# A change to a kernel

A Trainium2 kernel in raw Bass. Each change is traced through the code before it is run; then its result is given, and at the end why.

## The inputs

From the reference program:

~~~python
D_MODEL = 2048
BATCH = 1
SEQ = 256
DEPTH = 2
HEAD_DIM = 128
N_ATTN_HEADS = D_MODEL // (2 * HEAD_DIM)
N_CONV_GROUPS = D_MODEL // (2 * HEAD_DIM)
D_ATTN = N_ATTN_HEADS * HEAD_DIM
D_CONV = N_CONV_GROUPS * HEAD_DIM
D_MIX = D_ATTN + D_CONV
D_IN = 3 * D_ATTN + 3 * D_CONV
SPLIT_POINTS = (D_ATTN, 2 * D_ATTN, 3 * D_ATTN, 3 * D_ATTN + D_CONV, 3 * D_ATTN + 2 * D_CONV)
D_FF = 4 * D_MODEL
CONV_WIDTH = 3
DILATED_CONFIGS = ((128, 1), (512, 4), (2048, 16))
BAND_BLOCK = 128
ROPE_THETA = 10000.0
DEEPNORM_ALPHA = (2 * DEPTH) ** 0.25
DEEPNORM_BETA = (8 * DEPTH) ** -0.25
MOD_SCALE = 0.1
LN_EPS = 1e-5
RMS_EPS = 1e-6
NEG_INF = -1e30
kernel_name = "hymba_dilated_attn_shortconv_deepnorm_adaln"
_drawn_inputs = setup_inputs
def setup_inputs(seed: int = 0) -> dict:
    key = jax.random.key(seed)
    ks = jax.random.split(key, 16)
    f32 = jnp.float32
    col_scale = jnp.ones((D_IN,), f32).at[2 * D_ATTN:3 * D_ATTN].set(DEEPNORM_BETA)
    return {
        "x": jax.random.normal(ks[0], (BATCH, SEQ, D_MODEL), f32),
        "c": jax.random.normal(ks[1], (BATCH, D_MODEL), f32),
        "w_in": jax.random.normal(ks[2], (DEPTH, D_MODEL, D_IN), f32) * (D_MODEL ** -0.5) * col_scale,
        "conv_w": jax.random.normal(ks[3], (DEPTH, CONV_WIDTH, D_CONV), f32) * (CONV_WIDTH ** -0.5),
        "mix_norm_g": 1.0 + 0.02 * jax.random.normal(ks[4], (DEPTH, D_MIX), f32),
        "w_out": jax.random.normal(ks[5], (DEPTH, D_MIX, D_MODEL), f32) * (D_MIX ** -0.5) * DEEPNORM_BETA,
        "w_mod": jax.random.normal(ks[6], (DEPTH, D_MODEL, 6 * D_MODEL), f32) * (D_MODEL ** -0.5) * MOD_SCALE,
        "b_mod": 0.01 * jax.random.normal(ks[7], (DEPTH, 6 * D_MODEL), f32),
        "ln1_g": 1.0 + 0.02 * jax.random.normal(ks[8], (DEPTH, D_MODEL), f32),
        "ln1_b": 0.01 * jax.random.normal(ks[9], (DEPTH, D_MODEL), f32),
        "w_ff1": jax.random.normal(ks[10], (DEPTH, D_MODEL, D_FF), f32) * (D_MODEL ** -0.5) * DEEPNORM_BETA,
        "w_ff2": jax.random.normal(ks[11], (DEPTH, D_FF, D_MODEL), f32) * (D_FF ** -0.5) * DEEPNORM_BETA,
        "ln2_g": 1.0 + 0.02 * jax.random.normal(ks[12], (DEPTH, D_MODEL), f32),
        "ln2_b": 0.01 * jax.random.normal(ks[13], (DEPTH, D_MODEL), f32),
    }
def setup_inputs(seed=0):
    import zlib
    import numpy as np
    out = dict(_drawn_inputs(seed))
    spreads = {}
    factors = {'mix_norm_g': 5.493, 'ln1_b': 3.199, 'ln2_b': 3.284}
    for name, (base, spread) in spreads.items():
        noise = np.random.default_rng([zlib.crc32(name.encode()), seed]).standard_normal(out[name].shape)
        drawn = base * np.exp(spread * noise) if base else spread * noise
        out[name] = __import__('jax').numpy.asarray(drawn.astype(out[name].dtype))
    for name, factor in factors.items():
        out[name] = (out[name] * factor).astype(out[name].dtype)
    return out
~~~

## The kernel

This version passes the check below. Parts that the changes do not touch are left out, as marked.

~~~python
from contextlib import ExitStack
import numpy as np
import concourse.bass as bass
from concourse import mybir
F32 = mybir.dt.float32
F32R = mybir.dt.float32r
ALU = mybir.AluOpType
ACT = mybir.ActivationFunctionType
AX_X = mybir.AxisListType.X
P = 128
D = 2048
SEQ = 256
T = SEQ // P
DEPTH = 2
HEADS = 8
FF = 4 * D
# ... lines 17 to 19 left out
KC = D // P
GK = 2
GROUPS = KC // GK
NCOL = 512
GW = GK * NCOL
AHEAD = 4
RAW = 4
MODS = 4
U_IN = (6 * D // 2) // NCOL
U_OUT = D // NCOL
U_MIX = U_IN + U_OUT
BLOCKS = FF // D
U_LAYER = U_MIX + 2 * BLOCKS * (D // NCOL)
SLAB = 1024
# ... lines 34 to 46 stand in the diff
HEAD_AT = [[[27 + 2 * h for h in range(4)], [44 + 2 * h for h in range(4)]],
           [[20 + 2 * h for h in range(4)], [44 + 2 * h for h in range(4)]]]
O_AT = [[43, 59], [35, 59]]
Z_AT = [66, 90]
# ... lines 51 to 64 stand in the diff
def start_order(p):
    q, i = divmod(p, START_LABELS)
    return i // GK, GK * q + i % GK
def transpose_jobs():
    at, n = {}, 0
    def add(name, count):
        nonlocal n
        at[name] = n
        n += count
    for layer in range(DEPTH):
        modded = layer < DEPTH - 1
        if layer == 0:
            for q in range(START_SLABS):
                add(("start turn", 2 * q), 1)
                add(("start", q), 1)
# ... lines 80 to 106 stand in the diff
    JOB = transpose_jobs()
    ctx = ExitStack()
    with ctx:
        def sb(name, shape, dt=F32):
            return ctx.enter_context(nc.sbuf_tensor(name, shape, dt))
        def sem(name):
            return ctx.enter_context(nc.semaphore(name))
# ... lines 114 to 116 left out
        u_hi = sb("u_hi", [P, KC, SEQ], F32R)
        u_lo = sb("u_lo", [P, KC, SEQ], F32R)
        m_hi = sb("m_hi", [P, KC, SEQ], F32R)
        m_lo = sb("m_lo", [P, KC, SEQ], F32R)
        xt = sb("xt", [P, T, D])
        gate = sb("gate", [P, D])
        mod_raw = sb("mod_raw", [P, MODS, SLAB])
        mod_acc = sb("mod_acc", [P, 2, SLAB])
        utmp = sb("utmp", [P, 2, 2 * SEQ])
        Z = sb("Z", [P, 8200])
        start_raw = Z[:, 0:8 * SLAB].rearrange("p (s n) -> p s n", n=SLAB)
        hid = Z[:, 1024:2048].rearrange("p (t n) -> p t n", t=T)
        lngb = Z[:, 4096:8192].rearrange("p (s a n) -> p s a n", s=4, a=2)
        acc = Z[:, 4096:8192].rearrange("p (t n) -> p t n", t=T)
        S = Z[:, 0:768].rearrange("p (s n) -> p s n", s=2)
        PT = Z[:, 768:1536].rearrange("p (s n) -> p s n", s=2)
        rtmp = Z[:, 1536:2048]
        A = Z[:, 2048:3072].rearrange("p (t n) -> p t n", t=T)
        B = Z[:, 3072:4096].rearrange("p (t n) -> p t n", t=T)
# ... lines 136 to 141 left out
        idn = sb("idn", [P, P])
# ... lines 143 to 149 left out
        mod_col = sb("mod_col", [P, SLABS * SC])
        mod_b = sb("mod_b", [P, SLABS * SC])
# ... lines 152 to 171 left out
        banks = [ctx.enter_context(nc.psum_tensor(f"bank{i}", [P, NCOL], F32)) for i in range(8)]
        pacc = [banks[0:2], banks[2:4]]
        tb = banks[4:6]
        sbank, obank = banks[6], banks[7]
        small_in = sem("small_in")
        x_in = [sem(f"x_in{q}") for q in range(START_SLABS)]
        raw_in = [sem(f"raw_in{j}") for j in range(RAW)]
        start_in = [sem(f"start_in{j}") for j in range(8)]
        mod_in = [sem(f"mod_in{j}") for j in range(MODS)]
        gate_in = sem("gate_in")
        gb_in = [sem(f"gb_in{j}") for j in range(4)]
        hi_ready = sem("hi_ready")
        lo_ready = sem("lo_ready")
        pair_used = sem("pair_used")
# ... lines 186 to 189 left out
        acc_read = [sem(f"acc_read{i}") for i in range(2)]
        t_done = sem("t_done")
        t_read = [sem(f"t_read{i}") for i in range(2)]
# ... lines 193 to 212 left out
        hid_ready = sem("hid_ready")
# ... lines 214 to 217 left out
        block = ctx.enter_context(nc.Block())
# ... lines 219 to 226 stand in the diff
        def _(sp):
            small = [(idn[:], ident), (cs[:], cos), (sn[:], sin), (msk[:], mask), (mod_b[:], b_mod),
                     (mixg[:], mix_g), (cw[:], conv_w), (cc_in[:], cond_c), (lnc[:], ln_cols)]
            for dst, src in small:
                sp.dma_start(dst, src).then_inc(small_in, 16)
# ... lines 232 to 285 left out
        def _(act):
            step = [0]
            def sync(ins):
                ins.then_inc(act_step, 1)
                step[0] += 1
                act.wait_ge(act_step, step[0])
# ... lines 292 to 296 left out
            def ahead(unit, j):
                prepare(unit + (j + AHEAD) // GROUPS, (j + AHEAD) % GROUPS)
            def split(n, slot, job, bank, dst, chunk, affine=None):
                wait_job(act, job)
                if affine is None:
                    act.wait_ge(split_ready, n - 1)
                    nc.scalar.activation(utmp[:, slot, :], tb[bank][:], ACT.Copy).then_inc(t_read[bank], 1)
                else:
                    if not (isinstance(n, int) and n < 2):
                        act.wait_ge(split_ready, n - 1)
                    for c in range(2):
                        scale, bias = affine(chunk + c)
                        ins = nc.scalar.activation(utmp[:, slot, c * SEQ:(c + 1) * SEQ],
                                                   tb[bank][:, c * SEQ:(c + 1) * SEQ], ACT.Identity,
                                                   bias=bias, scale=scale)
                    ins.then_inc(t_read[bank], 1)
            def split_high(read, slot, bank, dst, chunk):
                act.wait_ge(t_read[bank], read)
                nc.scalar.activation(dst[:, chunk:chunk + 2, :], utmp[:, slot, :], ACT.Copy).then_inc(split_hi, 1)
# ... lines 316 to 328 left out
            def load_gate_bias(row):
                act.dma_start(gate[:], b_rows[row:row + 1, :].to_broadcast([P, D])).then_inc(gate_in, 16)
            def normalise(fill, s):
                if s == 0:
                    act.wait_ge(norm_ready, fill)
                sl = xt[:, 0, s * NCOL:(s + 1) * NCOL]
                nc.scalar.activation(sl, sl, ACT.Identity, bias=nmu[:, 0:1], scale=rst[:, 0:1]).then_inc(xhat_ready, 1)
            def deviation(n):
                act.wait_ge(var_ready, n + 1)
                nc.scalar.activation(sd[:], ve[:], ACT.Sqrt).then_inc(sd_ready, 1)
# ... lines 339 to 346 stand in the diff
                normalise(fill, 2)
                fill_job(fill, 2)
                fill_job(fill, 3)
                for j in range(GROUPS):
# ... lines 351 to 356 left out
                    side(j)
            def start_fill(q):
# ... lines 359 to 371 stand in the diff
                def side(u, j):
# ... lines 373 to 459 left out
                for u in range(U_MIX):
                    if u == 0 and layer:
                        fill_unit(2 * layer, base, lambda j: side(0, j))
                    else:
                        for j in range(GROUPS):
                            ahead(base + u, j)
                            side(u, j)
# ... lines 467 to 519 stand in the diff
            nc.scalar.activation(nsn[:], sn[:], ACT.Copy, scale=-1.0).then_inc(cond_exp, 1)
            for j in range(AHEAD):
# ... lines 522 to 531 left out
        def _(dve):
            step = [0]
            def sync(ins):
                ins.then_inc(dve_step, 1)
                step[0] += 1
                dve.wait_ge(dve_step, step[0])
# ... lines 538 to 541 left out
            def ahead(unit, j):
                prepare(unit + (j + AHEAD) // GROUPS, (j + AHEAD) % GROUPS)
            def mod_step(n, k, par, src, arrived, count):
                dve.wait_ge(arrived, count[1])
                a = mod_acc[:, par, :]
                if k == 0:
                    ins = nc.vector.tensor_scalar(a, src, cond[:, 0:1], None, ALU.mult)
                else:
                    dve.wait_ge(mod_used, count[0])
# ... lines 551 to 572 stand in the diff
                    job = job0 + i
                    wait_job(dve, job)
                    sl = slice(half * SLAB + i * NCOL, half * SLAB + (i + 1) * NCOL)
                    nc.vector.scalar_tensor_tensor(out=gate[:, sl], in0=tb[job % 2][:], scalar=1.0, in1=gate[:, sl],
                                                   op0=ALU.add, op1=ALU.add).then_inc(t_read[job % 2], 1)
            def split_low(n, src, hi, lo, chunk):
                dve.wait_ge(split_hi, n + 1)
                nc.vector.tensor_tensor(lo[:, chunk:chunk + 2, :], src, hi[:, chunk:chunk + 2, :].bitcast(F32),
                                        ALU.subtract).then_inc(split_ready, 1)
            def utmp_pair(slot):
                return utmp[:, slot, :].rearrange("p (c n) -> p c n", c=2)
# ... lines 584 to 586 left out
            def root(n, width):
# ... lines 588 to 591 left out
                sync(nc.vector.scalar_tensor_tensor(out=nt[:, w], in0=nt[:, w], scalar=-0.5, in1=ve[:, w],
# ... lines 593 to 606 stand in the diff
                nc.vector.scalar_tensor_tensor(out=nmu[:], in0=mv[:, :, 0], scalar=-1.0, in1=rst[:, 0:T],
                                               op0=ALU.mult, op1=ALU.mult).then_inc(norm_ready, 1)
# ... lines 609 to 620 left out
            def gain(fill, s):
# ... lines 622 to 626 left out
                sl = slice(s * NCOL, (s + 1) * NCOL)
                for t in range(T):
                    ins = nc.vector.tensor_tensor(xt[:, t, sl], xt[:, t, sl], lngb[:, s, 0, :], ALU.mult)
                sync(ins)
# ... lines 631 to 638 stand in the diff
                for i in range(4):
                    fill_low(fill, i)
                for j in range(GROUPS):
                    ahead(unit, j)
# ... lines 643 to 651 stand in the diff
            def start_mods(n, k0, count):
                for k in range(k0, k0 + count):
                    q = n * KC + k
# ... lines 655 to 661 stand in the diff
                nc.vector.tensor_scalar(u_scale[:, sl], mod_col[:, q * SC + 4:(q + 1) * SC], 1.0, None,
                                        ALU.add).then_inc(start_ready, 1)
# ... lines 664 to 676 left out
            def residual(unit, par, s, alpha):
                dve.wait_ge(pair_used, 8 * unit + 8)
                sl = slice(s * NCOL, (s + 1) * NCOL)
                for t in range(T):
                    pr = pacc[par][t]
                    ins = nc.vector.tensor_tensor(pr[:], pr[:], gate[:, sl], ALU.mult)
                sync(ins)
                for t in range(T):
                    ins = nc.vector.scalar_tensor_tensor(out=xt[:, t, sl], in0=xt[:, t, sl], scalar=alpha,
                                                         in1=pacc[par][t][:], op0=ALU.mult, op1=ALU.add)
                ins.then_inc(acc_read[par], 1)
                dve.wait_ge(acc_read[par], unit // 2 + 1)
                for t in range(T):
                    ins = nc.vector.bn_stats(stats[:, t, s, :], xt[:, t, sl])
                sync(ins)
            def mixer(layer):
# ... lines 693 to 707 stand in the diff
# ... lines 708 to 753 left out
                        if p == R_AT[g]:
                            for i in range(2):
# ... lines 756 to 763 left out
                                ins.then_inc(t_read[job % 2], 1)
                            for i in range(2):
                                n = SPLITS * layer + 12 + 2 * g + i
# ... lines 767 to 773 stand in the diff
                def rotate(p, u):
                    dve.wait_ge(pair_used, 8 * base + p + 1)
# ... lines 776 to 824 left out
                for u in range(U_MIX):
                    if u == 0 and layer:
                        fill_unit(2 * layer, base, lambda j: side(0, j))
                    else:
                        for j in range(GROUPS):
# ... lines 830 to 835 left out
                            ahead(base + u, j)
# ... lines 837 to 897 stand in the diff
                if s == 0:
                    u = U_LAYER * layer + U_MIX + 8 * (BLOCKS - 1)
                    dve.wait_ge(acc_read[(u - 1) % 2], (u - 1) // 2 + 1)
                for t in range(T):
                    ins = nc.vector.tensor_tensor(acc[:, t, sl], acc[:, t, sl], gate[:, sl], ALU.mult)
                sync(ins)
                for t in range(T):
                    ins = nc.vector.scalar_tensor_tensor(out=xt[:, t, sl], in0=xt[:, t, sl], scalar=ALPHA,
                                                         in1=acc[:, t, sl], op0=ALU.mult, op1=ALU.add)
                sync(ins)
            nc.vector.memset(ones[:], 1.0).then_inc(ones_ready, 1)
            nc.vector.memset(ve[:], 1.0).then_inc(ones_ready, 1)
            nc.vector.memset(zero[:], 0.0).then_inc(ones_ready, 1)
# ... lines 911 to 926 left out
            dve.wait_ge(norm_ready, 2 * DEPTH)
            for s in range(4):
                normalise(s)
# ... lines 930 to 943 stand in the diff
# ... lines 944 to 946 left out
                    for t in range(T):
                        o = acc_pair[t][:]
                        tok = slice(t * P, (t + 1) * P)
                        nc.tensor.matmul(o, hi[:, k, tok], wh, start=(k == 0), stop=False)
# ... lines 951 to 991 stand in the diff
                ins.then_inc(t_done, 1)
            def start_fill(q):
                pe.wait_ge(x_in[q], 16)
                for i in range(2):
# ... lines 996 to 1002 stand in the diff
                    unit, j = start_order(p)
# ... lines 1004 to 1016 left out
            def fill_unit(fill, unit, side):
                fill_slice(fill, 0)
                fill_slice(fill, 1)
# ... lines 1020 to 1041 stand in the diff
                            pe.wait_ge(rope_ready, 4 * layer + 2 * g + which + 1)
                            for i in range(2):
                                src = B if (layer, g, which) == (0, 0, 1) else A
# ... lines 1045 to 1111 left out
                        if p == R_AT[g]:
                            pe.wait_ge(rms_ready, 2 * layer + g + 1)
                            for i in range(2):
# ... lines 1115 to 1121 left out
                                ins.then_inc(t_done, 1)
                if layer == 0:
                    start_units(side)
                for u in range(START_UNITS if layer == 0 else 0, U_MIX):
# ... lines 1126 to 1177 stand in the diff
                mixer(layer)
# ... lines 1179 to 1195 left out
def kernel(x, c, w_in, conv_w, mix_norm_g, w_out, w_mod, b_mod, ln1_g, ln1_b, w_ff1, w_ff2, ln2_g, ln2_b):
# ... lines 1197 to 1202 left out
    w_mod, b_mod = np.array(w_mod), np.array(b_mod)
    cols = np.arange(2 * D).reshape(2, START_SLABS, NCOL).transpose(1, 0, 2).reshape(-1)
# ... lines 1205 to 1210 left out
    arrays = {
# ... lines 1212 to 1216 left out
        "w_ff1": _groups(np.asarray(w_ff1)),
# ... lines 1218 to 1224 stand in the diff
        "ln2_g": np.asarray(ln2_g), "ln2_b": np.asarray(ln2_b),
# ... lines 1226 to 1237 left out
~~~

## The check

Each version is built for the chip and then run in the instruction-level simulator with its race detector on. The run must end, and the outputs must be finite and agree with the reference within bounds. A version can fail by a data race, a semaphore race, a deadlock, NaN or inf, wrong values, a read of memory that it has not written, or a refusal by the build. The simulator fills memory that was never written with NaN and refuses most reads of bytes that still belong to an earlier tile.

## Change 1, to the kernel above

~~~diff
--- before.py
+++ after.py
@@ -34,13 +34,27 @@
 SC = SLAB // P
 SLABS = DEPTH * 6 * D // SLAB
 START_SLABS = 2 * D // SLAB
-MIX_SLABS = 6
-MIX_MOD_AT = [([17] * 4 + [p for p in range(18, 8 * 16) if p % 8 != 7])[:MIX_SLABS * KC],
-              [8 * u + j for u in range(1, 16) for j in range(7) if j != 3 or u >= 9][:MIX_SLABS * KC]]
-FF_MOD_AT = (1, 3, 4, 6)
+MIX_SLABS = (6, 4)
+FF_SLABS = (8, 2)
+MIXER_AT = [8 * U_LAYER * layer for layer in range(DEPTH)]
+FF_AT = [8 * (U_LAYER * layer + U_MIX) for layer in range(DEPTH)]
+FF_UNITS = 8 * BLOCKS
+def mod_positions():
+    mixer0 = ([17] * 4 + [p for p in range(18, 8 * U_MIX) if p % 8 != 7])[:MIX_SLABS[0] * KC]
+    ff0 = sorted([8 * w + j for w in range(1, FF_UNITS - 1) for j in (1, 3, 4, 6)]
+                 + [8 * w + 7 for w in (1, 2, 3, 9, 10, 11, 17, 18)])
+    mixer1 = sorted([8 * u + j for u in range(1, 15) for j in (0, 2, 4, 6) if u + j > 1]
+                    + [8 * u + 1 for u in (1, 2, 3, 4, 9, 10, 11, 12, 13)])
+    ff1 = sorted([8 * w + 4 for w in range(1, 25)] + [8 * w + 1 for w in range(1, 9)])
+    out = []
+    for base, count, local in ((MIXER_AT[0], MIX_SLABS[0], mixer0), (FF_AT[0], FF_SLABS[0], ff0),
+                               (MIXER_AT[1], MIX_SLABS[1], mixer1), (FF_AT[1], FF_SLABS[1], ff1)):
+        assert len(local) == count * KC
+        out += [base + p for p in local]
+    return out
+MOD_AT = mod_positions()
 SPLITS = 56
-LOOP_H = (0, 2, 4, 6)
-MOD_LAYER = MIX_SLABS + 8
+HID_J = 2
 QK_END = [[(19, 21), (31, 39)], [(7, 15), (31, 39)]]
 Q_AT = [[22, 34], [10, 34]]
 K_AT = [[25, 42], [18, 42]]
@@ -51,14 +65,25 @@
 B_AT = [72, 96]
 SSQ_AT = [74, 98]
 R_AT = [76, 100]
-def taken(layer):
-    return set(Q_AT[layer] + K_AT[layer] + O_AT[layer] + Z_AT + B_AT + R_AT
-               + [start + 3 for g in range(2) for start in HEAD_AT[layer][g]])
-RED_AT = [[min(p for p in range(MIX_MOD_AT[layer][KC * (i + 1) - 1] + 2, 8 * U_MIX) if p not in taken(layer))
-           for i in range(MIX_SLABS - 1)] for layer in range(DEPTH)]
-def gate_half(layer, i):
-    first = 0 if layer == 0 else 4
-    return i - first if i - first in (0, 1) else None
+TAKEN = set()
+for _layer in range(DEPTH):
+    TAKEN |= {MIXER_AT[_layer] + _p
+              for _p in (Q_AT[_layer] + K_AT[_layer] + O_AT[_layer] + Z_AT + B_AT + R_AT
+                         + [_start + 3 for _g in range(2) for _start in HEAD_AT[_layer][_g]])}
+    TAKEN |= {FF_AT[_layer] + 8 * _w + HID_J for _w in range(FF_UNITS) if 1 <= _w % 8 <= 4}
+GATE_SLABS = {12 * layer + 6 * part + 4 + half: (2 * layer + part, half)
+              for layer in range(DEPTH) for part in range(2) for half in range(2)}
+RED_NOT_BEFORE = {16: MIXER_AT[1] + 8, 17: MIXER_AT[1] + 12}
+def red_positions():
+    out = {}
+    for i in range(SLABS - START_SLABS):
+        n = START_SLABS + i
+        p = max(MOD_AT[KC * (i + 1) - 1] + 2, RED_NOT_BEFORE.get(n, 0))
+        while p in TAKEN or p in out:
+            p += 1
+        out[p] = n
+    return out
+RED_AT = red_positions()
 START_UNITS = 3
 START_LABELS = GK * START_UNITS
 START_LAST = START_LABELS * START_SLABS - START_LABELS - 1
@@ -80,27 +105,23 @@
                 add(("start turn", 2 * q + 1), 1)
         else:
             add(("fill", 2 * layer), 8)
-            add(("rows", 2 * layer), 4)
         side = []
         for g in range(2):
             side += [(Q_AT[layer][g], g, 0, "q", 2, g), (K_AT[layer][g], g, 1, "k", 2, g)]
             side += [(HEAD_AT[layer][g][h] + 3, g, 2, "p", 1, 4 * g + h) for h in range(4)]
             side += [(O_AT[layer][g], g, 3, "o", 2, g), (Z_AT[g], g, 4, "z", 2, g), (B_AT[g], g, 5, "b", 2, g),
                      (R_AT[g], g, 6, "r", 2, g)]
-        side += [(p, -1, 0, "red", 2 if layer == 0 and i < 2 else 1, i) for i, p in enumerate(RED_AT[layer])
-                 if not (layer and gate_half(layer, i) is not None)]
+        first, last = MIXER_AT[layer], FF_AT[layer]
+        side += [(p - first, -1, 0, "red", 2 if n in GATE_SLABS else 1, n) for p, n in RED_AT.items()
+                 if first <= p < last]
         for _, _, _, name, count, i in sorted(side):
-            add((name, layer, i), count)
-        if modded:
-            add(("red", layer, 5), 1)
+            add((name, i) if name == "red" else (name, layer, i), count)
         add(("fill", 2 * layer + 1), 8)
-        if not modded:
-            add(("rows", 2 * layer + 1), 4)
-        add(("loop", layer), 3 * (8 + 2 * modded))
-        add(("last h0", layer), 2)
-        if modded:
-            add(("last gate", layer), 4)
-        add(("last h1", layer), 6)
+        side = [(8 * (8 * block + s + 1) + HID_J, "hid", 2, (block, s)) for block in range(BLOCKS) for s in range(4)]
+        side += [(p - last, "red", 2 if n in GATE_SLABS else 1, n) for p, n in RED_AT.items()
+                 if last <= p < last + 8 * FF_UNITS]
+        for _, name, count, i in sorted(side):
+            add((name, i) if name == "red" else (name, layer) + i, count)
     return at
 def build(nc, x, cond_c, ln_cols, w_in, w_out, w_ff1, w_ff2, w_mod, b_mod, b_rows, conv_w, mix_g, ln1_g, ln1_b,
           ln2_g, ln2_b, cos, sin, mask, ident, out):
@@ -219,8 +240,6 @@
         start_acc = [pacc[1], [sbank, obank], pacc[0]]
         def norm_index(fill):
             return 6 * ((fill - 1) // 2) + (4 if fill % 2 else 5)
-        def at(b, per, const):
-            return const if b is None else b * per + const
         def wait_job(eng, n):
             eng.wait_ge(t_done, n + 1)
         @block.sync
@@ -339,8 +358,7 @@
             def fill_unit(fill, unit, side):
                 deviation(norm_index(fill))
                 normalise(fill, 0)
-                if fill >= 2:
-                    load_gate_bias(fill - 1)
+                load_gate_bias(fill)
                 normalise(fill, 1)
                 fill_job(fill, 0)
                 fill_job(fill, 1)
@@ -359,13 +377,13 @@
                 act.wait_ge(start_ready, q + 1)
                 fill_job(0, 2 * q)
                 fill_job(0, 2 * q + 1)
-            def relu_square(b, u0):
+            def relu_square(u0):
                 par = u0 % 2
-                act.wait_ge(pair_used, at(b, 64, 8 * u0 + 8))
+                act.wait_ge(pair_used, 8 * u0 + 8)
                 for t in range(T):
                     ins = nc.scalar.activation(hid[:, t, :], pacc[par][t][:], ACT.Relu)
                 ins.then_inc(acc_read[par], 1)
-                act.wait_ge(acc_read[par], at(b, 4, u0 // 2 + 1))
+                act.wait_ge(acc_read[par], u0 // 2 + 1)
                 nc.scalar.activation(hid[:], hid[:], ACT.Square).then_inc(hid_ready, 1)
             def mixer(layer):
                 base = U_LAYER * layer
@@ -467,53 +485,35 @@
                             q, i = divmod(8 * u + j, START_LABELS)
                             if layer == 0 and q + 1 < START_SLABS and i == START_LABELS - 2:
                                 start_fill(q + 1)
-            def gate_rows(job0):
-                for i in range(4):
-                    job = job0 + i
-                    wait_job(act, job)
-                    nc.scalar.activation(gate[:, i * NCOL:(i + 1) * NCOL], tb[job % 2][:],
-                                         ACT.Identity, bias=1.0).then_inc(t_read[job % 2], 1)
-            def hidden(layer, b, s, block_no, job0):
-                per = 8 + 2 * (layer < DEPTH - 1)
+            def turned(layer, block_no, s):
                 for i in range(2):
-                    n = at(b, 8, SPLITS * layer + 24 + 8 * block_no + 2 * s + i)
-                    bank = (job0 + i) % 2
-                    split(n, i, at(b, per, job0 + i), bank, m_hi, 4 * s + 2 * i)
-                    split_high(at(b, per // 2, (job0 + i) // 2 + 1), i, bank, m_hi, 4 * s + 2 * i)
+                    job = JOB[("hid", layer, block_no, s)] + i
+                    n = SPLITS * layer + 24 + 8 * block_no + 2 * s + i
+                    split(n, i, job, job % 2, m_hi, 4 * s + 2 * i)
+                    split_high(job // 2 + 1, i, job % 2, m_hi, 4 * s + 2 * i)
             def mlp(layer):
                 base = U_LAYER * layer + U_MIX
                 def after_up(j):
                     if j == 7:
-                        relu_square(None, base)
+                        relu_square(base)
                         act.wait_ge(x_ready, 4 * (2 * layer + 1))
                         for t in range(T):
                             nc.scalar.activation(acc[:, t, :], zero[:].to_broadcast([P, D]),
                                                  ACT.Copy).then_inc(acc_zero, 1)
                 fill_unit(2 * layer + 1, base, after_up)
-                with act.Fori(0, BLOCKS - 1) as b:
-                    for v in range(8):
-                        for j in range(GROUPS):
-                            ahead(b * 8 + (base + 1 + v), j)
-                            if v < 4 and j == 2:
-                                hidden(layer, b, v, 0, JOB[("loop", layer)] + LOOP_H[v])
-                        if v in (0, 1, 2, 7):
-                            relu_square(b, base + 1 + v)
-                last = base + 8 * (BLOCKS - 1) + 1
                 final = layer == DEPTH - 1
-                for v in range(7):
+                for w in range(1, FF_UNITS):
+                    block_no, s = divmod(w, 8)
                     for j in range(GROUPS):
-                        if not (final and v == 6 and j + AHEAD >= GROUPS):
-                            ahead(last + v, j)
-                        if v < 4 and j == 2:
-                            job0 = JOB[("last h0", layer)] if v == 0 else JOB[("last h1", layer)] + 2 * (v - 1)
-                            hidden(layer, None, v, BLOCKS - 1, job0)
-                        if not final and v == 0 and j == 5:
-                            gate_rows(JOB[("last gate", layer)])
-                        if v == 4 and j == 0:
+                        if not (final and w == FF_UNITS - 1 and j + AHEAD >= GROUPS):
+                            ahead(base + w, j)
+                        if 1 <= s <= 4 and j == HID_J:
+                            turned(layer, block_no, s - 1)
+                        if w == FF_UNITS - 3 and j == 0:
                             act.wait_ge(split_ready, SPLITS * (layer + 1))
                             load_gb(2 * layer + 2)
-                    if v < 3:
-                        relu_square(None, last + v)
+                    if s < 4:
+                        relu_square(base + w)
             act.wait_ge(small_in, 16 * 9)
             act.wait_ge(ones_ready, 3)
             nc.scalar.activation(cc_e[:], cc_in[:], ACT.Exp, scale=-1.0).then_inc(cond_exp, 1)
@@ -551,22 +551,25 @@
                     ins = nc.vector.scalar_tensor_tensor(out=a, in0=src, scalar=cond[:, k:k + 1], in1=a,
                                                          op0=ALU.mult, op1=ALU.add)
                 ins.then_inc(mod_used, 1)
-            def mod_next(q, loop=None):
-                k, par = q % KC, q // KC % 2
+            def mod_next(q):
                 first = START_SLABS * KC
-                if loop is None:
-                    count = (first + q, 16 * (q // MODS + 1))
-                else:
-                    count = (loop * 32 + (first + q), loop * (16 * 32 // MODS) + 16 * (q // MODS + 1))
-                mod_step(None, k, par, mod_raw[:, q % MODS, :], mod_in[q % MODS], count)
-            def reduced(n, job, bank, loop_n=None):
+                mod_step(None, q % KC, q // KC % 2, mod_raw[:, q % MODS, :], mod_in[q % MODS],
+                         (first + q, 16 * (q // MODS + 1)))
+            def mods(p):
+                for q, at in enumerate(MOD_AT):
+                    if at == p:
+                        mod_next(q)
+            def slab_done(p):
+                n = RED_AT.get(p)
+                if n in GATE_SLABS:
+                    gate_sum(GATE_SLABS[n][1], JOB[("red", n)], GATE_SLABS[n][0] + 1)
+                elif n is not None:
+                    reduced(n, JOB[("red", n)])
+            def reduced(n, job):
                 wait_job(dve, job)
-                if loop_n is None:
-                    cols = slice(n * SC, (n + 1) * SC)
-                    o, b = mod_col[:, cols], mod_b[:, cols]
-                else:
-                    o, b = mod_col[:, bass.ds(loop_n, SC)], mod_b[:, bass.ds(loop_n, SC)]
-                nc.vector.tensor_tensor(o, tb[bank][:, 0:SC], b, ALU.add).then_inc(t_read[bank], 1)
+                cols = slice(n * SC, (n + 1) * SC)
+                nc.vector.tensor_tensor(mod_col[:, cols], tb[job % 2][:, 0:SC], mod_b[:, cols],
+                                        ALU.add).then_inc(t_read[job % 2], 1)
             def gate_sum(half, job0, row):
                 dve.wait_ge(gate_in, 16 * row)
                 for i in range(2):
@@ -593,14 +596,11 @@
                                                     op0=ALU.mult, op1=ALU.mult))
                 return nc.vector.scalar_tensor_tensor(out=rst[:, w], in0=nt[:, w], scalar=1.5, in1=rst[:, w],
                                                       op0=ALU.add, op1=ALU.mult)
-            def statistics(fill, slab=None):
+            def statistics(fill):
                 for t in range(T):
                     ins = nc.vector.bn_aggr(mv[:, t, :], stats[:, t, :, :])
                 sync(ins)
                 nc.vector.tensor_scalar(ve[:, 0:T], mv[:, :, 1], LN_EPS, None, ALU.add).then_inc(var_ready, 1)
-                if slab is not None:
-                    reduced(slab[0], slab[1], slab[1] % 2)
-                    dve.wait_ge(t_read[slab[1] % 2], slab[1] // 2 + 1)
                 if fill < 2 * DEPTH:
                     modulation(fill)
                 sync(root(norm_index(fill), T))
@@ -631,8 +631,8 @@
                 for t in range(T):
                     ins = nc.vector.tensor_tensor(xt[:, t, sl], xt[:, t, sl], lngb[:, s, 1, :], ALU.add)
                 ins.then_inc(x_ready, 1)
-            def fill_unit(fill, unit, side, slab=None):
-                statistics(fill, slab)
+            def fill_unit(fill, unit, side):
+                statistics(fill)
                 dve.wait_ge(norm_ready, fill)
                 for s in range(4):
                     normalise(s)
@@ -643,9 +643,6 @@
                     if j in (1, 4):
                         fill_low(fill, 4 if j == 1 else 6)
                         fill_low(fill, 5 if j == 1 else 7)
-                    if fill >= 2 and j == 5:
-                        gate_sum(0, JOB[("rows", fill)], fill)
-                        gate_sum(1, JOB[("rows", fill)] + 2, fill)
                     if j in (2, 3, 5, 6):
                         gain(fill, (2, 3, 5, 6).index(j))
                     side(j)
@@ -655,7 +652,7 @@
                     mod_step(n, k, n % 2, start_raw[:, q % 8, :], start_in[q % 8], (q, 16 * (q // 8 + 1)))
             def start_scale(q):
                 job = JOB[("start", q)]
-                reduced(q, job, job % 2)
+                reduced(q, job)
                 dve.wait_ge(t_read[job % 2], job // 2 + 1)
                 sh, sl = slice(q * SC, q * SC + 4), slice(4 * q, 4 * q + 4)
                 nc.vector.tensor_copy(u_shift[:, sl], mod_col[:, sh])
@@ -693,15 +690,9 @@
                 base = U_LAYER * layer
                 def side(u, j):
                     p = 8 * u + j
-                    if p in MIX_MOD_AT[layer] and not (layer == 0 and p == START_LAST):
-                        mod_next(MIX_MOD_AT[layer].index(p) + layer * MOD_LAYER * KC)
-                    for i, at in enumerate(RED_AT[layer]):
-                        if p == at and gate_half(layer, i) is None:
-                            n = START_SLABS + layer * MOD_LAYER + i
-                            job = JOB[("red", layer, i)]
-                            reduced(n, job, job % 2)
-                        elif p == at and layer == 0:
-                            gate_sum(i, JOB[("red", layer, i)], 1)
+                    if not (layer == 0 and p == START_LAST):
+                        mods(MIXER_AT[layer] + p)
+                    slab_done(MIXER_AT[layer] + p)
                     for g in range(2):
                         for which in range(2):
                             if p == QK_END[layer][g][which]:
@@ -767,7 +758,7 @@
                                 split_low(n, Y[:, 2 * i:2 * i + 2, :], m_hi, m_lo, 8 + 4 * g + 2 * i)
                     if p == 8 * U_IN:
                         for i in range(2):
-                            job = JOB[("rows", 2)] + 2 + i if layer else JOB[("red", 0, 1)] + i
+                            job = JOB[("red", 12 * layer + 5)] + i
                             dve.wait_ge(t_read[job % 2], job // 2 + 1)
                     if j == 7 and u >= U_IN:
                         residual(base + u, u % 2, u - U_IN, ALPHA)
@@ -837,61 +828,37 @@
                             side(u, j)
             def mlp(layer):
                 base = U_LAYER * layer + U_MIX
-                modded = layer < DEPTH - 1
-                stride = 8 + 2 * modded
-                q0 = (layer * MOD_LAYER + MIX_SLABS) * KC
-                slab0 = START_SLABS + layer * MOD_LAYER + MIX_SLABS
-                fill_unit(2 * layer + 1, base, lambda j: None,
-                          (START_SLABS + layer * MOD_LAYER + 5, JOB[("red", layer, 5)]) if modded else None)
-                loop0 = JOB[("loop", layer)]
-                with dve.Fori(0, BLOCKS - 1) as b:
-                    q = 0
-                    for v in range(8):
-                        unit = b * 8 + (base + 1 + v)
-                        for j in range(GROUPS):
-                            ahead(unit, j)
-                            if modded and j in FF_MOD_AT:
-                                mod_next(q0 + q, loop=b)
-                                q += 1
-                            if v < 4 and j == 2:
-                                for i in range(2):
-                                    n = b * 8 + (SPLITS * layer + 24 + 2 * v + i)
-                                    split_low(n, utmp_pair(i), m_hi, m_lo, 4 * v + 2 * i)
-                            if modded and (v, j) in ((4, 1), (7, 7)):
-                                off = 8 + (v == 7)
-                                reduced(None, b * stride + (loop0 + off), (loop0 + off) % 2,
-                                        loop_n=b * (2 * SC) + (slab0 + (v == 7)) * SC)
-                        if 3 <= v < 7:
-                            par = (v + 1) % 2
-                            s = v - 3
-                            sl = slice(s * NCOL, (s + 1) * NCOL)
-                            dve.wait_ge(pair_used, 8 * unit + 8)
-                            if v == 3:
+                final = layer == DEPTH - 1
+                fill_unit(2 * layer + 1, base, lambda j: None)
+                for w in range(1, FF_UNITS):
+                    block_no, s = divmod(w, 8)
+                    for j in range(GROUPS):
+                        if not (final and w == FF_UNITS - 1 and j + AHEAD >= GROUPS):
+                            ahead(base + w, j)
+                        mods(8 * (base + w) + j)
+                        if 1 <= s <= 4 and j == HID_J:
+                            for i in range(2):
+                                n = SPLITS * layer + 24 + 8 * block_no + 2 * (s - 1) + i
+                                split_low(n, utmp_pair(i), m_hi, m_lo, 4 * (s - 1) + 2 * i)
+                        slab_done(8 * (base + w) + j)
+                        if w in (FF_UNITS - 6, FF_UNITS - 5) and j == 5:
+                            s0 = 2 * (w - (FF_UNITS - 6))
+                            fold(layer, s0)
+                            fold(layer, s0 + 1)
+                    if s >= 4:
+                        par = (base + w) % 2
+                        if block_no == BLOCKS - 1:
+                            residual(base + w, par, s - 4, 1.0)
+                        else:
+                            sl = slice((s - 4) * NCOL, (s - 3) * NCOL)
+                            dve.wait_ge(pair_used, 8 * (base + w) + 8)
+                            if s == 4:
                                 dve.wait_ge(acc_zero, T * (layer + 1))
                             for t in range(T):
                                 ins = nc.vector.tensor_tensor(acc[:, t, sl], pacc[par][t][:], acc[:, t, sl], ALU.add)
                             ins.then_inc(acc_read[par], 1)
-                last = base + 8 * (BLOCKS - 1) + 1
-                final = layer == DEPTH - 1
-                q = q0 + 32 * (BLOCKS - 1)
-                for v in range(7):
-                    for j in range(GROUPS):
-                        if not (final and v == 6 and j + AHEAD >= GROUPS):
-                            ahead(last + v, j)
-                        if modded and (j in FF_MOD_AT or (v < 4 and j == 7)):
-                            mod_next(q)
-                            q += 1
-                        if v < 4 and j == 2:
-                            for i in range(2):
-                                n = 8 * (BLOCKS - 1) + SPLITS * layer + 24 + 2 * v + i
-                                split_low(n, utmp_pair(i), m_hi, m_lo, 4 * v + 2 * i)
-                        if v in (1, 2) and j == 5:
-                            fold(layer, 2 * (v - 1))
-                            fold(layer, 2 * (v - 1) + 1)
-                    if v >= 3:
-                        residual(last + v, (v + 1) % 2, v - 3, 1.0)
             def fold(layer, s):
-                job = (JOB[("rows", 2 * layer + 1)] if layer else JOB[("last gate", layer)]) + s
+                job = JOB[("red", 12 * layer + 10 + s // 2)] + s % 2
                 dve.wait_ge(t_read[job % 2], job // 2 + 1)
                 sl = slice(s * NCOL, (s + 1) * NCOL)
                 par = s % 2
@@ -930,14 +897,10 @@
                 gain(2 * DEPTH, s)
         @block.tensor
         def _(pe):
-            def begin_job(job, bank=None, reads=None):
-                bank = job % 2 if bank is None else bank
-                if reads is None:
-                    reads = job // 2
-                    if reads < 1:
-                        return tb[bank]
-                pe.wait_ge(t_read[bank], reads)
-                return tb[bank]
+            def begin_job(job):
+                if job >= 2:
+                    pe.wait_ge(t_read[job % 2], job // 2)
+                return tb[job % 2]
             def group(label, slot, k0, acc_pair, hi, lo):
                 pe.wait_ge(lo_ready, label + 1)
                 for kk in range(GK):
@@ -951,41 +914,37 @@
                         nc.tensor.matmul(o, lo[:, k, tok], wh, start=False, stop=False)
                         ins = nc.tensor.matmul(o, hi[:, k, tok], wl, start=False, stop=(k == KC - 1))
                 ins.then_inc(pair_used, 1)
-            def unit_groups(b, u0, hi, lo, operand=None, side=None):
-                par = u0 % 2
-                unit = at(b, 8, u0)
+            def unit_groups(unit, hi, lo, operand=None, side=None):
+                par = unit % 2
                 for j in range(GROUPS):
-                    if j == 0 and u0 >= 2:
-                        pe.wait_ge(acc_read[par], at(b, 4, u0 // 2))
+                    if j == 0 and unit >= 2:
+                        pe.wait_ge(acc_read[par], unit // 2)
                     if operand is not None:
                         pe.wait_ge(split_ready, operand + (j + 1))
                     group(8 * unit + j, j % AHEAD, GK * j, pacc[par], hi, lo)
                     if side is not None:
                         side(j)
-            def reduce_slab(par, job, bank=None, reads=None, steps=None):
-                b = begin_job(job, bank, reads)
+            def reduce_slab(par, job, steps):
+                b = begin_job(job)
                 pe.wait_ge(mod_used, steps)
                 for c in range(SC):
                     ins = nc.tensor.matmul(b[:, c:c + 1], mod_acc[:, par, c * P:(c + 1) * P], ones[:, 0:1],
                                            start=True, stop=True)
                 ins.then_inc(t_done, 1)
-            def gate_rows(part, job0, after):
-                pe.wait_ge(t_read[after % 2], after // 2 + 1)
-                for i in range(4):
-                    b = begin_job(job0 + i)
-                    for c in range(4):
-                        col = part * KC + 4 * i + c
-                        ins = nc.tensor.matmul(b[:, c * P:(c + 1) * P], mod_col[:, col:col + 1].to_broadcast([P, P]),
-                                               idn[:], start=True, stop=True)
-                    ins.then_inc(t_done, 1)
             def gate_slab(par, job0, steps):
                 for i in range(2):
                     b = begin_job(job0 + i)
                     pe.wait_ge(mod_used, steps)
                     nc.tensor.matmul(b[:], ones[:, 0:1].to_broadcast([P, P]), mod_acc[:, par, i * NCOL:(i + 1) * NCOL],
                                      start=True, stop=True).then_inc(t_done, 1)
-            def turn(job, src, bank=None, reads=None):
-                b = begin_job(job, bank, reads)
+            def slab_sum(p):
+                n = RED_AT.get(p)
+                if n in GATE_SLABS:
+                    gate_slab(n % 2, JOB[("red", n)], (n + 1) * KC)
+                elif n is not None:
+                    reduce_slab(n % 2, JOB[("red", n)], (n + 1) * KC)
+            def turn(job, src):
+                b = begin_job(job)
                 for c in range(2):
                     for t in range(T):
                         ins = nc.tensor.transpose(b[:, c * SEQ + t * P:c * SEQ + (t + 1) * P], src(c, t), idn[:])
@@ -996,7 +955,7 @@
                     c0 = 4 * q + 2 * i
                     turn(JOB[("start turn", 2 * q + i)], lambda c, t: xt[:, t, (c0 + c) * P:(c0 + c + 1) * P])
                     if i == 0:
-                        reduce_slab(q % 2, JOB[("start", q)], steps=KC * (q + 1))
+                        reduce_slab(q % 2, JOB[("start", q)], KC * (q + 1))
             def start_units(side):
                 start_fill(0)
                 for p in range(START_SLABS * START_LABELS):
@@ -1020,22 +979,13 @@
                 def both(j):
                     if j in (1, 3):
                         fill_slice(fill, 2 if j == 1 else 3)
-                    if fill >= 2 and j == 5:
-                        steps = (START_SLABS + MOD_LAYER + (MIX_SLABS if fill == 3 else 0)) * KC
-                        gate_slab(0, JOB[("rows", fill)], steps)
-                        gate_slab(1, JOB[("rows", fill)] + 2, steps)
                     side(j)
-                unit_groups(None, unit, u_hi, u_lo, operand=fill // 2 * SPLITS + fill % 2 * 16, side=both)
+                unit_groups(unit, u_hi, u_lo, operand=fill // 2 * SPLITS + fill % 2 * 16, side=both)
             def mixer(layer):
                 base = U_LAYER * layer
                 def side(u, j):
                     p = 8 * u + j
-                    for i, at in enumerate(RED_AT[layer]):
-                        done = (START_SLABS + layer * MOD_LAYER + i + 1) * KC
-                        if p == at and gate_half(layer, i) is None:
-                            reduce_slab(i % 2, JOB[("red", layer, i)], steps=done)
-                        elif p == at and layer == 0:
-                            gate_slab(i % 2, JOB[("red", layer, i)], done)
+                    slab_sum(MIXER_AT[layer] + p)
                     for g in range(2):
                         if p in (Q_AT[layer][g], K_AT[layer][g]):
                             name, which = ("q", 0) if p == Q_AT[layer][g] else ("k", 1)
@@ -1126,52 +1076,27 @@
                     if u == 0:
                         fill_unit(2 * layer, base, lambda j: side(0, j))
                     elif u < U_IN:
-                        unit_groups(None, base + u, u_hi, u_lo, side=lambda j: side(u, j))
+                        unit_groups(base + u, u_hi, u_lo, side=lambda j: side(u, j))
                     else:
-                        unit_groups(None, base + u, m_hi, m_lo, side=lambda j: side(u, j),
+                        unit_groups(base + u, m_hi, m_lo, side=lambda j: side(u, j),
                                     operand=SPLITS * layer + 8 if u == U_IN else None)
-                if layer < DEPTH - 1:
-                    reduce_slab(1, JOB[("red", layer, 5)],
-                                steps=(START_SLABS + layer * MOD_LAYER + 6) * KC)
             def mlp(layer):
                 base = U_LAYER * layer + U_MIX
-                modded = layer < DEPTH - 1
-                stride = 8 + 2 * modded
-                steps0 = (START_SLABS + layer * MOD_LAYER + MIX_SLABS) * KC
-                split0 = SPLITS * layer + 24
-                def turn_hidden(unit_index, job, bank=None, reads=None):
-                    pe.wait_ge(hid_ready, unit_index)
-                    for i in range(2):
-                        turn(job + i, lambda c, t: hid[:, t, (2 * i + c) * P:(2 * i + c + 1) * P],
-                             None if bank is None else (bank + i) % 2,
-                             None if reads is None else reads(i))
+                def side(w, j):
+                    block_no, s = divmod(w, 8)
+                    if 1 <= s <= 4 and j == HID_J:
+                        pe.wait_ge(hid_ready, 16 * layer + 4 * block_no + s)
+                        for i in range(2):
+                            turn(JOB[("hid", layer, block_no, s - 1)] + i,
+                                 lambda c, t: hid[:, t, (2 * i + c) * P:(2 * i + c + 1) * P])
+                    slab_sum(8 * (base + w) + j)
                 fill_unit(2 * layer + 1, base, lambda j: None)
-                loop0 = JOB[("loop", layer)]
-                with pe.Fori(0, BLOCKS - 1) as b:
-                    for v in range(8):
-                        def side(j, v=v):
-                            if v < 4 and j == 2:
-                                turn_hidden(b * 4 + (16 * layer + v + 1), b * stride + (loop0 + 2 * v),
-                                            bank=(loop0 + 2 * v) % 2,
-                                            reads=lambda i: b * (stride // 2) + (loop0 + 2 * v + i) // 2)
-                            if modded and (v, j) in ((4, 1), (7, 7)):
-                                off = 8 + (v == 7)
-                                reduce_slab(int(v == 7), b * stride + (loop0 + off), bank=(loop0 + off) % 2,
-                                            reads=b * (stride // 2) + (loop0 + off) // 2,
-                                            steps=b * 32 + (steps0 + KC * (1 + (v == 7))))
-                        up = v in (0, 1, 2, 7)
-                        unit_groups(b, base + 1 + v, u_hi if up else m_hi, u_lo if up else m_lo,
-                                    operand=b * 8 + split0 if v == 3 else None, side=side)
-                last = base + 8 * (BLOCKS - 1) + 1
-                for v in range(7):
-                    def side(j, v=v):
-                        if v < 4 and j == 2:
-                            turn_hidden(16 * layer + 4 * (BLOCKS - 1) + v + 1,
-                                        JOB[("last h0", layer)] if v == 0 else JOB[("last h1", layer)] + 2 * (v - 1))
-                        if modded and v == 0 and j == 5:
-                            gate_rows(6 * layer + 5, JOB[("last gate", layer)], loop0 + 9)
-                    unit_groups(None, last + v, u_hi if v < 3 else m_hi, u_lo if v < 3 else m_lo,
-                                operand=split0 + 8 * (BLOCKS - 1) if v == 3 else None, side=side)
+                for w in range(1, FF_UNITS):
+                    block_no, s = divmod(w, 8)
+                    up = s < 4
+                    unit_groups(base + w, u_hi if up else m_hi, u_lo if up else m_lo,
+                                operand=SPLITS * layer + 24 + 8 * block_no if s == 4 else None,
+                                side=lambda j: side(w, j))
             pe.wait_ge(ones_ready, 3)
             pe.wait_ge(small_in, 16 * 9)
             for layer in range(DEPTH):
@@ -1218,7 +1143,7 @@
         "w_ff2": _groups(np.asarray(w_ff2)),
         "w_mod": wm.reshape(-1, P, SLAB),
         "b_mod": b_mod.reshape(SLABS * SC, P).T,
-        "b_rows": b_mod.reshape(DEPTH, 2, 3, D)[:, :, 2].reshape(DEPTH * 2, D)[[0, 2, 3]],
+        "b_rows": b_mod.reshape(DEPTH, 2, 3, D)[:, :, 2].reshape(DEPTH * 2, D),
         "conv_w": np.asarray(conv_w).reshape(DEPTH * 3 * 8, P).T,
         "mix_g": np.asarray(mix_norm_g).reshape(DEPTH * KC, P).T,
         "ln1_g": np.asarray(ln1_g), "ln1_b": np.asarray(ln1_b),
~~~

### Trace

1. The hunks, in diff order.
 - Constants: `MOD_AT`, `TAKEN` and `RED_AT` become global label positions.
 - `transpose_jobs`: "rows", "loop" and "last" jobs give way to "hid" and "red" jobs.
 - `at` is removed, and `load_gate_bias(fill)` now runs for every fill unit.
 - ACT: `relu_square` and `turned` use plain numbers, the `Fori` is unrolled, and `gate_rows` is gone.
 - DVE: `mod_next`, `mods`, `slab_done`, `reduced`, `statistics`, the mixer side, `mlp` and `fold` change. They touch `mod_acc`, `mod_col`, `gate`, `tb` and `t_read`.
 - PE: `begin_job`, `unit_groups`, `reduce_slab`, `slab_sum` and `mlp` change.
 - `b_rows` keeps all four rows.

2. Sizes. U_IN=12, U_MIX=16, U_LAYER=48, FF_UNITS=32, KC=16, SLABS=24, START_SLABS=4. So `MIXER_AT`=[0,384] and `FF_AT`=[128,512]. The asserts ask for 96, 128, 64 and 32 entries.
 - mixer0 is cut to 96 and ends at 122.
 - ff0 has 30·4+8=128.
 - mixer1 has 14·4−1+9=64.
 - ff1 has 24+8=32.
 All four hold, and 20 slabs equal 24−4.

3. Does a k=0 write to `mod_acc[:, par]` reach a slab that PE has not summed? `mod_step` waits only for the load when k is 0. The order must come from DVE having passed `wait_job` for slab n−2. Mixer 0 by hand:
 - slab 4 ends at 30, 32 is taken, red 33
 - slab 5 ends at 49, 51 is taken, red 52
 - slab 6 starts at 50, ends at 67, red 69
 - slab 7 starts at 68, red 87
 - slab 8 starts at 86, red 106
 - slab 9 starts at 105, ends at 122, red 124
 Every start is later than the red two slabs back (50>33, 68>52, 86>69, 105>87).

4. The same in FF 0, relative to 128.
 - slab 10 ends at 33, 34 is not tried, red 35
 - slab 11 ends at 65, red 67
 - slab 12 starts at 67, ends at 92, red 94
 - slab 13 starts at 94, ends at 123, red 125
 - slab 14 starts at 124, ends at 151, red 153
 - slab 15 starts at 153, ends at 182, red 184
 - slab 16 starts at 185 and slab 17 at 217, ending at 214 and 246
 Slab 12 starts after 35, slab 13 after 67, slab 14 after 94, slab 15 after 125, slab 16 after 153, slab 17 after 184. Slabs 10 and 11 start after reds 106 and 124 of mixer 0.

5. Slabs 16 and 17 are held by `RED_NOT_BEFORE` to 392 and 396. Can slab 18 overwrite slab 16? mixer1 starts at local 9, label 393. `slab_done(392)` runs one label earlier and `gate_sum` waits for both jobs. Slab 19 starts at local 34, past 396−384=12. Local 8 and 12 are not in `TAKEN`, so neither red is moved. Closed, with one label to spare.

6. The rest of layer 1. Slab 18 ends at 33, 35 is taken, red 36. Slab 19 ends at 64, 66 is taken, red 67. Slab 20 starts at 66, ends at 90, red 92. Slab 21 starts at 92, ends at 118, red 120. In FF 1 slab 22 ends at 68, red 70, and slab 23 ends at 196, red 198. Parity reuse stays ordered (66>36, 92>67).

7. Does job numbering follow the order in which PE issues? Mixer side positions are all in `TAKEN`, so reds never tie with them. Hid jobs sit at 8w+2 for w%8 in 1..4, also in `TAKEN`. Reds 392 and 396 fall in the range of mixer 1, after fill 2's eight jobs. Each hid, red and gate job raises `t_read[job % 2]` once, so `begin_job`'s `job // 2` is exact.

8. `gate` gains a DMA at fill 1. Could it overwrite the mixer's gate while a residual reads it? `load_gate_bias` follows `deviation`, which waits for `var_ready`. DVE raises that after the residual's gate product has been waited for by `sync(ins)`. At fill 2 and 3 the same chain covers FF and mixer residuals. Row counts are 1, 2, 3, 4, so `gate_sum` waits for 16, 32, 48, 64. Each DMA is issued after the previous count was waited for, so none are in flight together. Load of row 0 is in left-out lines; the former sequence of rows 1 and 2 for fills 2 and 3 with selection [0,2,3] implies it.

9. Are the gate slabs the right columns? `GATE_SLABS` is 4,5,10,11,16,17,22,23. The old `gate_rows(6*layer+5, ...)` read columns 80..95, slabs 10 and 11. The old fill 2 and 3 counted to 18 and 24 slabs, so 16,17 and 22,23. `gate_sum` adds 1.0, PSUM and the bias row, which equals the old `bias=1.0` on a column with `mod_b`.

10. The wait after slab 9's `reduced` in `statistics` is removed. The Trainium skill's VectorE page says a same-engine read after write needs a semaphore. Slab 9 is now read at 124, and unit 15's `residual` at 127 does `sync(ins)` on later DVE instructions. That queue is strict FIFO, so the `mod_col` write is finished before `modulation(1)`. For fill 2 the last red is 312, and for fill 3 it is 504, with residuals at 383 and 511 in between. Slab data 6..9, 12..15 and 18..21 are therefore ready.

11. Gate reads. Mixer residuals start after p=96, where the wait names slab 5 or 17, reduced at 52 or 12. `fold` at w=26 and 27 names slabs 10,11 or 22,23, the last at w=24, and waits for all four jobs before the block-3 residual. Closed.

12. The unrolled FF. Old v in the loop is w=8b+1+v. First trip w=1: turn waits `hid_ready` 16·layer+1, set by `relu_square(base)`. Middle w=12: s=4, turn waits 4+4=8, operand is 24+8. Last w=31: `residual(base+31, 1, 3, 1.0)`, old par (6+1)%2=1. `relu_square` runs at s<4, 16 times a layer. Split numbers are 24+8b+2(s−1)+i, ending at 55, so `split_ready` 56 at w=29 is right. The `ahead` omission matches old v=6. `acc_zero` is waited for at s=4.

13. Deadlock? PE at a red label p needs DVE's mods up to p−2. DVE needs PE only to produce labels up to its own, then waits for the job that PE issues in that label's side. No wait points forwards. The Python lambdas over `w` and `i` are called at once, so late binding does no harm.

14. The loads into `mod_raw` and the handling of label 17 are in left-out lines. The count is still 320 steps in the same q order, and `mod_next(q)` with q alone keeps its values.

15. Weighing. The riskiest new access is the k=0 write of slab 18 at label 393 against PE's read of slab 16. `wait_job` inside `gate_sum` at label 392 closes it. No fault was found in the printed lines, and a pass is expected.

Verdict before the run: it passes the check (chance of passing: 88 in 100).

### Result

The version passed the check. It also gave the right result on a Trainium2 chip.

## Why change 1 passed

A near version failed with a data race:

~~~text
RaceCondition: Single-core race (core 0)
READ(gate) without proper synchronization with prior op WRITE(gate) that updates gate_in to 48, but this READ only waited on gate_in >= 32. The prior op is SDMA packets on HWDGE queue of Activation (qActDynamicHW) engines 0,1,2,3,4,5,6,7,8,9,10,11,12,13,14,15 (#10 on engine 0).
Prior Instruction I-3158 : ACT DMACopy wait:S[folded]>=1 out=[dt.float32@gate_set:[[2048, 128], [1, 2048]]] in=[dt.float32@b_rows_dram_set+4096:[[0, 128], [1, 2048]]] queue=qActDynamicHW mode=Copy oob_is_err=True cce_op=AluOpType.bypass single_packet=False ant_dge_precooked=True  update:S[gate_in]+=16
[cut]
~~~

From that version to this one (the hunks that bear on the fault; 3 others are left out):

~~~diff
--- before.py
+++ after.py
@@ -44,6 +44,6 @@
     ff0 = sorted([8 * w + j for w in range(1, FF_UNITS - 1) for j in (1, 3, 4, 6)]
                  + [8 * w + 7 for w in (1, 2, 3, 9, 10, 11, 17, 18)])
-    mixer1 = sorted([8 * u + j for u in range(1, 15) for j in (0, 2, 4, 6)]
-                    + [8 * u + 1 for u in (1, 2, 3, 9, 10, 11, 12, 13)])
+    mixer1 = sorted([8 * u + j for u in range(1, 15) for j in (0, 2, 4, 6) if u + j > 1]
+                    + [8 * u + 1 for u in (1, 2, 3, 4, 9, 10, 11, 12, 13)])
     ff1 = sorted([8 * w + 4 for w in range(1, 25)] + [8 * w + 1 for w in range(1, 9)])
     out = []
@@ -74,5 +74,5 @@
 GATE_SLABS = {12 * layer + 6 * part + 4 + half: (2 * layer + part, half)
               for layer in range(DEPTH) for part in range(2) for half in range(2)}
-RED_NOT_BEFORE = {16: FF_AT[0] + 8 * 29, 17: FF_AT[0] + 8 * 31}
+RED_NOT_BEFORE = {16: MIXER_AT[1] + 8, 17: MIXER_AT[1] + 12}
 def red_positions():
     out = {}
@@ -515,7 +513,4 @@
                             act.wait_ge(split_ready, SPLITS * (layer + 1))
                             load_gb(2 * layer + 2)
-                        if not final and w == FF_UNITS - 4 and j == 4:
-                            act.wait_ge(folded, layer + 1)
-                            load_gate_bias(2 * layer + 2)
                     if s < 4:
                         relu_square(base + w)
~~~

`gate` is one buffer. It holds the second gate of layer 0 until the last feed-forward residual. `fold` at `w` 26 and 27 is not its last reader, because `residual(base + w, par, s - 4, 1.0)` multiplies by `gate` at `w` 28 to 31.

In the near version ACT waited for `folded`, which by its name follows the folds (the line that raises it is not printed), then loaded row 2 at `w == FF_UNITS - 4`, which is 28. The message shows that DMA: `b_rows` offset 4096, or 2 × 2048, raising `gate_in` to 48. Its reader had waited only for 32, so it is likely a residual product; the message does not name it.

Here `load_gate_bias(fill)` follows `deviation(...)`, which waits for `var_ready`. DVE raises that in `statistics`, after every residual's gate product has passed `sync(ins)`. The deciding rule, from the code and message, is that the overwrite must be ordered after the last reader.

The later load moves slabs 16 and 17 to labels 392 and 396. `side` calls `mods` before `slab_done`, so a mod step at 392 would overwrite slab 16's half of `mod_acc`. The filter `u + j > 1` removes that step. Slab 18 starts at 393, after `gate_sum` has waited for both jobs.

The trace in hindsight. The forecast was right. Step 8 decided it: it traced the `gate` DMA through `deviation` and `var_ready` to the residual's `sync(ins)`, the order that the near version lacked. Step 5 closed the companion risk, slab 18 at 393 against slab 16 at 392. The label, slab, job and split numbers recount as written. Step 8's row 0 load rests on left-out lines and an inference from the old row selection, and step 14 on the left-out `mod_raw` loads. The simulator pass settles both for the checker; the separate chip run gave the right result.

To carry over. When a load into a single reused buffer moves, find the last reader of the old contents, here the four residuals after `fold`, and check that the load's wait covers it. Then check that accumulator halves held for the later sum are not restarted in the same label.
